# A change to a kernel

A Trainium2 kernel in Tile. Each change is traced through the code before it is run; then its result is given, and at the end why.

## The inputs

From the reference program:

~~~python
D_MODEL = 2048
BATCH = 1
SEQ = 256
DEPTH = 1
DEC_BATCH = 8
DEC_SEQ = 1
PAST_LEN = 256
PAGE_SIZE = 128
N_HEADS = 8
HEAD_DIM = 128
KV_HEADS = 2
HPG = N_HEADS // KV_HEADS
ATTN_DIM = N_HEADS * HEAD_DIM
KV_DIM = KV_HEADS * HEAD_DIM
POOL_DIM = D_MODEL - ATTN_DIM
POOL_WINDOWS = (2, 4, 8, 16)
POOL_GROUPS = len(POOL_WINDOWS)
POOL_GW = POOL_DIM // POOL_GROUPS
POOL_BUF = max(POOL_WINDOWS) - 1
N_BRANCH = 3
PROJ_DIM = ATTN_DIM + 2 * N_BRANCH * KV_DIM + N_BRANCH * N_HEADS + POOL_DIM
ROT_DIM = HEAD_DIM // 4
ROPE_THETA = 500000.0
CMP_LEN = 32
CMP_STRIDE = 16
CMP_HID = HEAD_DIM
SEL_BLOCK = 64
SEL_TOPK = 16
WINDOW = 512
WIN_QBLK = 128
SEL_QBLK = 64
D_FF = 4 * D_MODEL
EPS = 1e-6
SCALE = HEAD_DIM ** -0.5
FORCE_SCORE = 1e4
NEG_INF = -1e30
kernel_name = 'nsa_pool_hybrid_step'
_drawn_inputs = setup_inputs
def setup_inputs(seed: int = 0) -> dict:
    key = jax.random.key(seed)
    ks = jax.random.split(key, 24)
    f32 = jnp.float32
    nrm = lambda k, shape, scale: jax.random.normal(k, shape, f32) * scale
    gain = lambda k: 1.0 + 0.05 * jax.random.normal(k, (DEPTH, D_MODEL), f32)
    n_pages = PAST_LEN // PAGE_SIZE
    n_used = DEC_BATCH * n_pages
    n_phys = n_used + max(1, n_used // 4)
    wb = min(WINDOW, PAST_LEN)
    page_table = jax.random.permutation(ks[5], n_phys)[:n_used].reshape(DEC_BATCH, n_pages).astype(jnp.int32)
    return {
        'x_prompt': nrm(ks[0], (BATCH, SEQ, D_MODEL), 1.0),
        'x_sample': nrm(ks[1], (DEC_BATCH, DEC_SEQ, D_MODEL), 1.0),
        'cache_kv': nrm(ks[2], (DEPTH, n_phys, PAGE_SIZE, 4, KV_HEADS, HEAD_DIM), 1.0),
        'state_win_kv': nrm(ks[3], (DEPTH, DEC_BATCH, wb, 2, KV_HEADS, HEAD_DIM), 1.0),
        'state_pool': nrm(ks[4], (DEPTH, DEC_BATCH, POOL_BUF, POOL_DIM), 1.0),
        'page_table': page_table,
        'norm_mix_pre': gain(ks[6]),
        'w_in': nrm(ks[7], (DEPTH, D_MODEL, PROJ_DIM), D_MODEL ** -0.5),
        'cmp_pos_k': nrm(ks[8], (DEPTH, CMP_LEN, HEAD_DIM), 0.1),
        'cmp_w1_k': nrm(ks[9], (DEPTH, CMP_LEN * HEAD_DIM, CMP_HID), (CMP_LEN * HEAD_DIM) ** -0.5),
        'cmp_w2_k': nrm(ks[10], (DEPTH, CMP_HID, HEAD_DIM), CMP_HID ** -0.5),
        'cmp_pos_v': nrm(ks[11], (DEPTH, CMP_LEN, HEAD_DIM), 0.1),
        'cmp_w1_v': nrm(ks[12], (DEPTH, CMP_LEN * HEAD_DIM, CMP_HID), (CMP_LEN * HEAD_DIM) ** -0.5),
        'cmp_w2_v': nrm(ks[13], (DEPTH, CMP_HID, HEAD_DIM), CMP_HID ** -0.5),
        'pool_w': nrm(ks[14], (DEPTH, POOL_GROUPS, POOL_GW, POOL_GW), POOL_GW ** -0.5),
        'pool_scale': 0.5 + 0.1 * jax.random.normal(ks[15], (DEPTH, POOL_DIM), f32),
        'w_o': nrm(ks[16], (DEPTH, D_MODEL, D_MODEL), D_MODEL ** -0.5),
        'norm_mix_post': gain(ks[17]),
        'norm_mlp_pre': gain(ks[18]),
        'w_up': nrm(ks[19], (DEPTH, D_MODEL, D_FF), D_MODEL ** -0.5),
        'w_down': nrm(ks[20], (DEPTH, D_FF, D_MODEL), D_FF ** -0.5),
        'norm_mlp_post': gain(ks[21]),
    }
def setup_inputs(seed=0):
    import zlib
    import numpy as np
    out = dict(_drawn_inputs(seed))
    spreads = {}
    factors = {'cmp_pos_k': 8.0}
    for name, (base, spread) in spreads.items():
        noise = np.random.default_rng([zlib.crc32(name.encode()), seed]).standard_normal(out[name].shape)
        drawn = base * np.exp(spread * noise) if base else spread * noise
        out[name] = __import__('jax').numpy.asarray(drawn.astype(out[name].dtype))
    for name, factor in factors.items():
        out[name] = (out[name] * factor).astype(out[name].dtype)
    return out
~~~

## The kernel

This version passes the check below. Parts that the changes do not touch are left out, as marked.

~~~python
from contextlib import ExitStack
import numpy as np
import concourse.bass as bass
import concourse.tile as tile
from concourse import mybir
from concourse._compat import with_exitstack
F32 = mybir.dt.float32
F32R = mybir.dt.float32r
I32 = mybir.dt.int32
AF = mybir.ActivationFunctionType
ALU = mybir.AluOpType
AX = mybir.AxisListType
D = 2048
SEQ = 256
NB = 8
T = SEQ + NB
HD = 128
NH = 8
KT = D // 128
# ... lines 20 to 38 left out
NCST = _n
def _constants():
# ... lines 41 to 56 left out
    tq = np.arange(256).reshape(2, 128)
# ... lines 58 to 91 left out
def nsa_pool_step(ctx: ExitStack, tc: tile.TileContext, ins, outs):
# ... lines 93 to 95 left out
    (y_p, y_s, kv_p, kv_s, win_p, win_s, pool_p, pool_s) = outs
    ctx.enter_context(tc.manual_schedule())
    def pool(stack, name, bufs, side="left", **kw):
# ... lines 99 to 106 left out
    def pmain():
        return ps_main.tile([128, 512], F32, name="pm", tag="pm")
    def pmisc():
        return ps_misc.tile([128, 512], F32, name="px", tag="px")
    def pacc(tag):
        return ps_acc.tile([128, 512], F32, name="pa", tag=tag)
    cs = const.tile([128, NCST], F32, name="cs")
    def C(name, rows=128):
        o, w = _OFF[name]
        return cs[:rows, o:o + w]
# ... lines 117 to 119 left out
    tp = pool(tst, "tp", 2, side="right")
# ... lines 121 to 127 left out
    more = {"from": 0, "to": 0}
    def chunk(src, a, b):
        plan.append((src, a, b))
        return len(plan) - 1
    def dma_to(n):
        while done["dma"] < min(n, len(plan)):
            i = done["dma"]
            src, a, b = plan[i]
            raw = wp.tile([128, 2048], F32, name="raw", tag="raw")
            dst = raw[:, :a * b].rearrange("p (a b) -> p a b", a=a)
            if i == 0:
                for h in range(2):
                    s_ = slice(h * (a // 2), (h + 1) * (a // 2))
                    nc.sync.dma_start(dst[:, s_], src[:, s_])
            else:
# ... lines 143 to 149 stand in the diff
            _, a, b = plan[i]
            hw = a * b // 2
            r = raws[i][:, j * hw:(j + 1) * hw]
            h_ = done["conv"]
            if more["from"] <= h_ < more["to"]:
                t_ = more["tiles"][(h_ - more["from"]) // 2]
                o = 2048 * ((h_ - more["from"]) % 2)
                wh, wl = t_[:, o:o + hw], t_[:, o + 1024:o + 1024 + hw]
            else:
# ... lines 159 to 165 stand in the diff
                dma_to(i + 4)
    def mm3(out, wh, wl, xh, xl, first, last):
        nc.tensor.matmul(out, wh, xh, start=first, stop=False)
        nc.tensor.matmul(out, wh, xl, start=False, stop=False)
        nc.tensor.matmul(out, wl, xh, start=False, stop=last)
# ... lines 171 to 177 stand in the diff
            for h in range(2):
                if before:
                    before(2 * ci + h)
                hh = 2 * c + h
                conv_to(hh + 1)
                wh, wl = halves.pop(hh)
                for m in range(4):
                    s = slice(m * 128, (m + 1) * 128)
                    for k in range(2):
# ... lines 187 to 194 stand in the diff
    clock = {"now": 0, "n": 0}
    waiting = []
    def later(d, fn):
        waiting.append((clock["now"] + d, clock["n"], fn))
        clock["n"] += 1
    def tick():
        clock["now"] += 1
        due = sorted(w for w in waiting if w[0] <= clock["now"])
        waiting[:] = [w for w in waiting if w[0] > clock["now"]]
        for _, _, fn in due:
            fn()
    def flush():
        while waiting:
            tick()
    def run(main, fill=None, ratio=1.0):
        acc_ = 0.0
        for _ in main:
            tick()
            acc_ += ratio
            while fill is not None and acc_ >= 1.0:
                acc_ -= 1.0
                if next(fill, "end") == "end":
                    fill = None
    def idle(n):
        for _ in range(n):
            yield
    def chain(*gens):
        for g_ in gens:
            yield from g_
    def drain(gen):
        for _ in gen:
            pass
    def merge(a, b, na, nb):
        ea = eb = 0.0
        live = {"a": a, "b": b}
        while live:
            k = "a" if ("b" not in live or ("a" in live and ea / na <= eb / nb)) else "b"
            if next(live[k], "end") == "end":
                del live[k]
                continue
            if k == "a":
                ea += 1
            else:
                eb += 1
            yield
# ... lines 240 to 251 left out
    o_attn = [lin_plan(w_o, 0, 512 * q, list(range(8))) for q in range(4)]
    NFC = DFF // 128 // FFC
    ups, downs = [], []
# ... lines 255 to 286 left out
    ones = const.tile([128, 128], F32, name="ones")
# ... lines 288 to 333 left out
    def rstd_of(dst, src, v):
        a, b = v
        nc.vector.tensor_scalar(a, src, 1.0 / D, EPS, op0=ALU.mult, op1=ALU.add)
        nc.scalar.activation(b, a, AF.Sqrt)
        nc.vector.reciprocal(dst, b)
        nc.vector.scalar_tensor_tensor(b, dst, -0.5, dst, op0=ALU.mult, op1=ALU.mult)
        nc.vector.tensor_tensor(b, b, a, op=ALU.mult)
        nc.vector.scalar_tensor_tensor(dst, b, 1.5, dst, op0=ALU.add, op1=ALU.mult)
    rvs = const.tile([128, 2, 10], F32, name="rvs")
    def first_norm():
        nc.scalar.activation(xs_rows, xs_rows, AF.Square, accum_out=ss[:, 8:9])
        s2 = tp.tile([128, 3], F32, name="s2t", tag="s2t", bufs=1)
        nc.vector.memset(s2[:, 2:3], 1.0)
        yield
        pr2 = pmisc()
        nc.tensor.matmul(pr2[:8, 0:1], C("tok16"), ss[:, 8:9], start=True, stop=True)
        nc.vector.tensor_reduce(s2[:, 0:2], ss[:, 0:8].rearrange("p (i c) -> p i c", i=2), axis=AX.X, op=ALU.add)
        nc.vector.tensor_copy(s2[:8, 2:3], pr2[:8, 0:1])
        rstd_of(rtok, s2, (rvs[:, 0, 0:3], rvs[:, 1, 0:3]))
        nc.vector.tensor_scalar(nrtok, rtok, -1.0, None, op0=ALU.mult)
        dg = tp.tile([128, T], F32, name="dg", tag="hx", bufs=1)
        for i in range(3):
            w = 128 if i < 2 else NB
            nc.vector.tensor_scalar(dg[:, i * 128:i * 128 + w], ident[:, :w], rtok[:, i:i + 1], None, op0=ALU.mult)
        yield from idle(3)
        pr = pmisc()
        nc.tensor.matmul(pr[:, :T], ones, dg, start=True, stop=True)
# ... lines 361 to 363 left out
        nc.gpsimd.tensor_tensor(zc[:, 0:2, :], zc[:, 0:2, :], rB[:, None, :].to_broadcast([128, 2, T]), op=ALU.mult)
        nc.gpsimd.tensor_tensor(zc[:, 2:4, :], zc[:, 2:4, :], rB[:, None, :].to_broadcast([128, 2, T]), op=ALU.mult)
        yield
    zq = [zp.tile([128, 4, T], F32, name=f"zq{i}") for i in range(2)]
    zc = zp.tile([128, 4, T], F32, name="zc")
    kx = zp.tile([128, 2, 16 + T], F32, name="kx")
    zvs = zp.tile([128, 2, T], F32, name="zvs")
    zw = zp.tile([128, 4, T], F32, name="zw")
    def z_evac(dst):
        def f(m, ps):
            nc.vector.tensor_tensor(dst(m), ps[:, :T], rB, op=ALU.mult)
# ... lines 375 to 387 stand in the diff
            pages.append(nc.sync.value_load(pt_i[0:1, j:j + 1], min_val=0, max_val=cache.shape[1] - 1))
    def page_rows(dst, b, page, slot):
        nc.sync.dma_start(dst, cache[0, bass.ds(pages[2 * b + page], 1), :, slot].rearrange("o p g d -> p (o g d)"))
    gw = tp.tile([128, KT, 32], F32, name="gw", tag="gw", bufs=1)
    G = const.tile([128, 3, 24], F32, name="G")
    def gates():
        nc.vector.tensor_tensor(gw, gw, g1[:, :, None].to_broadcast([128, KT, 32]), op=ALU.mult)
# ... lines 395 to 401 left out
        gT = tp.tile([128, T], F32, name="gT", tag="sm", bufs=2)
        nc.vector.tensor_copy(gT, pgt[:, :T])
        yield
        for i, (a, n) in enumerate(((0, 128), (128, 128), (256, 8))):
# ... lines 406 to 408 left out
            nc.vector.tensor_scalar(G[:n, i, :], G[:n, i, :], 1.0, None, op0=ALU.add)
# ... lines 410 to 412 left out
    vcR = zp.tile([128, 2, 128], F32, name="vcR")
    vcP = zp.tile([16, 2, 128], F32, name="vcP")
    def split(dst_h, dst_l, src):
        nc.scalar.activation(dst_h, src, AF.Copy)
        nc.vector.tensor_tensor(dst_l, src, dst_h.bitcast(F32), op=ALU.subtract)
    def cmp_tiles():
# ... lines 419 to 446 stand in the diff
                    o = g * 256 + page * 128
                    nc.tensor.transpose(pp[:, o:o + 128], rows[:, page, g * 128:(g + 1) * 128], ident)
            o = [r[:, :, 0:256].rearrange("p r (g x) -> p g x r", g=2)[:, :, 16 * b:16 * b + 16, :] for r in (Rh, Rl)]
            split(o[0], o[1], pp.rearrange("p (g x r) -> p g x r", g=2, r=16))
            yield
    def cmp_prompt(Rh, Rl, zt):
        for g in range(2):
            c0 = 256 + 16 * g
            o = [r[:, :, c0:c0 + 16].rearrange("p r c -> p c r") for r in (Rh, Rl)]
            split(o[0], o[1], zc[:, zt + g, 0:SEQ].rearrange("p (c r) -> p c r", r=16))
            yield
    def cmp_hidden(chunks, Rh, Rl, res):
        ph = pacc("pP")
        for c in range(2):
            for h in range(2):
                hh = 2 * chunks[c] + h
                conv_to(hh + 1)
                wh, wl = halves.pop(hh)
                s = slice(c, c + NCOL)
                for k in range(8):
                    i = 8 * h + k
                    mm3(ph[:, :NCOL], wh[:, k, :], wl[:, k, :], Rh[:, i, s], Rl[:, i, s],
                        c == 0 and i == 0, c == 1 and i == 15)
                    if k == 1:
                        conv_to(hh + 2)
                    if k % 2:
                        yield
        res.append(ph)
    def cmp_out(slot, w2s, ph):
        hx = tp.tile([128, 288], F32, name="hx", tag="hx", bufs=1)
        hu = tp.tile([128, 288], F32, name="hu", tag="hu", bufs=1)
        pb = tp.tile([128, 1], F32, name="pb", tag="pb", bufs=1)
        nc.vector.tensor_copy(pb, ph[:, 288:289])
        nc.vector.tensor_scalar(hx, ph[:, :288], pb, None, op0=ALU.add)
# ... lines 481 to 512 left out
    def v_rows():
        tiles = [zvs[:, 0, :], zvs[:, 1, :], zw[:, 2, :], zw[:, 3, :]]
        for i in range(3):
            n, s = (128, slice(i * 128, (i + 1) * 128)) if i < 2 else (8, slice(SEQ, T))
            pp = pmisc()
            for m in range(4):
                nc.tensor.transpose(pp[:n, m * 128:(m + 1) * 128], tiles[m][:, s], ident)
            dst = vrows[:, i] if i < 2 else vnew
            nc.vector.tensor_copy(dst, pp[:n].rearrange("p (a d) -> p a d", a=4))
            if i < 2:
                nc.gpsimd.dma_start(kv_p[0, 0, s, 3], dst[:, 0:2, :])
                nc.gpsimd.dma_start(win_p[0, 0, s, 1], dst[:, 2:4, :])
            else:
                nc.gpsimd.dma_start(kv_s[0, :, 0, 3], dst[:, 0:2, :])
                nc.gpsimd.dma_start(win_s[0, :, 255, 1], dst[:, 2:4, :])
            yield
    def k_rows(stage):
        for which in range(2):
            if which == 0:
                tiles = [zc[:, m, :] for m in range(4)]
            else:
                tiles = [kx[:, 0, 16:], kx[:, 1, 16:], zw[:, 0, :], zw[:, 1, :]]
            for i in range(3):
                n, s = (128, slice(i * 128, (i + 1) * 128)) if i < 2 else (8, slice(SEQ, T))
                pp = pmisc()
# ... lines 538 to 560 stand in the diff
    def pool_diff(u, q):
        for cc in range(2):
            c = 2 * q + cc
            w = POOLW[c]
            uu = u[:, 2 * cc:2 * cc + 2, :]
            cur, sh = uu, 1
            while sh < w:
                nxt = tp.tile([128, 2, 272], F32, name="nxt", tag="sm", bufs=2)
                lo = 2 * sh - 1
                nc.gpsimd.tensor_tensor(nxt[:, :, lo:272], cur[:, :, lo:272], cur[:, :, lo - sh:272 - sh], op=ALU.add)
# ... lines 571 to 577 left out
            d = tp.tile([128, 2, T], F32, name="d", tag="d", bufs=1)
            nc.vector.scalar_tensor_tensor(d[:, :, SEQ:T], uu[:, :, 272:272 + NB], 1.0 / w - 1.0,
                                           pu[:, :16].rearrange("p (k b) -> p k b", k=2), op0=ALU.mult, op1=ALU.add)
            yield
            nc.vector.scalar_tensor_tensor(d[:, :, 0:SEQ], cur[:, :, 16:272], 1.0 / w, uu[:, :, 16:272],
                                           op0=ALU.mult, op1=ALU.subtract)
            nc.vector.tensor_tensor(d[:, :, 0:16], cur[:, :, 16:32],
                                    C("inv")[:, None, 16 * c:16 * c + 16].to_broadcast([128, 2, 16]), op=ALU.mult)
            nc.vector.tensor_tensor(d[:, :, 0:16], d[:, :, 0:16], uu[:, :, 16:32], op=ALU.subtract)
            dh = tp.tile([128, 2, T], F32R, name="dh", tag="s2", bufs=5)
            dl = tp.tile([128, 2, T], F32R, name="dl", tag="s2", bufs=5)
            split(dh, dl, d)
            dpart[c] = (dh, dl)
            yield
        pp = pmisc()
        for m in range(4):
            nc.tensor.transpose(pp[:23, m * 128:(m + 1) * 128], u[:, m, 16 + 241:16 + T], ident)
        so = tp.tile([128, 512], F32, name="so", tag="d", bufs=1)[:23]
        nc.vector.tensor_copy(so, pp[:23])
        nc.gpsimd.dma_start(pool_p[0, 0, :, q * 512:(q + 1) * 512], so[0:15])
        nc.gpsimd.dma_start(pool_s[0, :, 14, q * 512:(q + 1) * 512], so[15:23])
        yield
    def pool_map(ch, q):
        for cc in range(2):
            c = 2 * q + cc
            hh = 2 * ch + cc
            conv_to(hh + 1)
            wh, wl = halves.pop(hh)
            dh, dl = dpart[c]
            for e in range(2):
                ps = pmain()
                for k in range(2):
                    s = slice(e * 128, (e + 1) * 128)
                    mm3(ps[:, :T], wh[:, k, s], wl[:, k, s], dh[:, k, :], dl[:, k, :], k == 0, k == 1)
                j = 2 * c + e
                def evac(j=j, ps=ps):
                    nc.scalar.activation(cc_hi[:, 8 + j, :], ps[:, :T], AF.Copy, scale=gsc[:, j:j + 1])
                    nc.vector.scalar_tensor_tensor(cc_lo[:, 8 + j, :], ps[:, :T], gsc[:, j:j + 1],
                                                   cc_hi[:, 8 + j, :].bitcast(F32), op0=ALU.mult, op1=ALU.subtract)
                later(1, evac)
                if e == 0:
                    conv_to(hh + 2)
                yield
    def scores(g, i, st):
        w = 128 * (i + 1)
        qs = slice(i * 128, (i + 1) * 128)
        mask = C("mk1") if i else C("mk0")
        eS = ap1.tile([128, 4, 272], F32, name="eS", tag="es", bufs=4)[:, :, :16 + w]
        den = ap1.tile([128, 12], F32, name="den", tag="den")
        nmx = ap1.tile([128, 12], F32, name="nmx", tag="nmx")
        st.update(eS=eS, den=den)
        def expo(e, j):
            s4 = slice(4 * j, 4 * j + 4)
            nc.vector.tensor_reduce(nmx[:, s4], e, axis=AX.X, op=ALU.max, negate=True)
# ... lines 632 to 646 stand in the diff
                st.update(eW=eW)
            hb = min(4, 512 // width)
            hb = 2 if hb == 3 else hb
            for h0 in range(0, 4, hb):
                pS = pmisc()
                pv = pS[:, :hb * width].rearrange("p (h k) -> p h k", h=hb)
                for h in range(hb):
                    nc.tensor.matmul(pv[:, h, :], zq[g][:, h0 + h, qs], kmat, start=True, stop=True)
                nc.vector.tensor_tensor(e[:, h0:h0 + hb, :], pv, mk[:, None, :].to_broadcast([128, hb, width]),
# ... lines 656 to 664 stand in the diff
                yield
        yield from idle(3 if i else 1)
        nc.vector.tensor_reduce(den[:, 0:4], eS[:, :, 0:16], axis=AX.X, op=ALU.add)
        nc.vector.tensor_scalar(den, den, 1e-30, None, op0=ALU.max)
        nc.vector.reciprocal(den, den)
        nc.vector.tensor_tensor(den.rearrange("p (b h) -> p b h", b=3), den.rearrange("p (b h) -> p b h", b=3),
                                G[:, i, 12 * g:12 * g + 12].rearrange("p (h b) -> p b h", b=3), op=ALU.mult)
        for j, e in enumerate((eS[:, :, 0:16], eS[:, :, 16:], eW)):
            eng = nc.gpsimd if j == 2 else nc.vector
            eng.tensor_tensor(e, e, den[:, 4 * j:4 * j + 4, None].to_broadcast([128, 4, e.shape[2]]), op=ALU.mult)
        yield from idle(2)
    def values(g, i, st):
        qs = slice(i * 128, (i + 1) * 128)
        eS, eW = st["eS"], st["eW"]
        parts = [(eS[:, :, 0:16], 16, vcP[:, g, :])]
        for k in range(i + 1):
            parts.append((eS[:, :, 16 + 128 * k:144 + 128 * k], 128, vrows[:, k, g, :]))
        for k in range(i + 1):
            parts.append((eW[:, :, 128 * k:128 * k + 128], 128, vrows[:, k, 2 + g, :]))
        po = pacc("pP")
        n = len(parts)
        pend = None
        def pv(j, pT):
            _, kw, lhsT = parts[j]
            nc.tensor.matmul(po, lhsT, pT[:kw], start=j == 0, stop=j == n - 1)
        for j, (e, kw, _) in enumerate(parts):
            pp = pmisc()
            for h in range(4):
                nc.tensor.transpose(pp[:kw, h * 128:(h + 1) * 128], e[:, h, :], ident)
            pT = ap1.tile([128, 512], F32, name="pT", tag="pT", bufs=4)
            nc.scalar.activation(pT[:kw], pp[:kw], AF.Copy)
            yield
            if pend is not None:
                pv(*pend)
                yield
# ... lines 700 to 706 stand in the diff
        for i in range(2):
            st = {}
            a = scores(g, i, st)
# ... lines 710 to 716 stand in the diff
        def load():
            n, b = divmod(len(loaded), NB)
            if n == 0:
                r = ap.tile([128, 4, 256], F32, name="rows", tag="rows", bufs=3)
                for page in range(2):
                    page_rows(r[:, page, :], b, page, 2)
                nc.sync.dma_start(r[:, 2:4, :], st_win[0, b, :, 0].rearrange("(c p) g d -> p c (g d)", p=128))
                loaded.append(r)
            elif n < 3:
                c = n - 1
                r = ap.tile([128, 4, 256], F32, name="rows", tag="rows", bufs=3)
                for k in range(2):
                    page_rows(r[:, 2 * k, :], b + k, c, 3)
                    nc.sync.dma_start(r[:, 2 * k + 1, :],
                                      st_win[0, b + k, c * 128:(c + 1) * 128, 1].rearrange("p g d -> p (g d)"))
                loaded.extend((r, r))
        for _ in range(2):
            load()
        qs = ap.tile([128, 64], F32, name="qs", tag="qs", bufs=1)
        for g in range(2):
            nc.vector.tensor_copy(qs[:, 32 * g:32 * g + 32].rearrange("p (b h) -> p b h", b=8),
                                  zq[g][:, :, SEQ:T].rearrange("p h b -> p b h"))
        nc.vector.tensor_copy(qm.rearrange("p g (b c) -> p g b c", c=36)[:, :, :, 0:4],
                              qs.rearrange("p (g b h) -> p g b h", g=2, b=8))
# ... lines 741 to 743 left out
        nc.vector.tensor_tensor(gr[:, 0, :], pw_[:, :24], C("gsel"), op=ALU.mult)
        nc.vector.tensor_tensor(gr[:, 1, :], pw_[:, :24], C("gselc"), op=ALU.mult)
        gs = ap.tile([128, 2], F32, name="gs", tag="gs", bufs=1)
        nc.vector.tensor_reduce(gs, gr, axis=AX.X, op=ALU.add)
# ... lines 748 to 758 left out
        pS = pmisc()
# ... lines 760 to 764 left out
        pS = pacc("pS")
# ... lines 766 to 771 left out
        for b in range(NB):
            load()
            r = loaded[b]
            for br in range(2):
                pp = pmisc()
# ... lines 777 to 789 left out
            if b == 1:
                pp = pmisc()
                for i in range(2):
                    nc.tensor.transpose(pp[:, i * 64:(i + 1) * 64], ec[:, i * 128:(i + 1) * 128], ident[:64, :64])
                ect = ap.tile([128, 2, 64], F32, name="ect", tag="ect", bufs=1)
                nc.vector.tensor_copy(ect, pp[:, :128].rearrange("p (a r) -> p a r", a=2))
# ... lines 796 to 805 left out
        for br in range(2):
            for g in range(2):
                p0 = 32 * (2 * br + g)
                nc.tensor.matmul(pN[p0:p0 + 32, 0:8], qs[:, 32 * g:32 * g + 32],
                                 zw[:, g, SEQ:T] if br else kx[:, g, 16 + SEQ:], start=True, stop=True)
        es = ap.tile([128, T], F32, name="es_s", tag="es_s", bufs=1)
        nc.scalar.activation(es[:, 0:256], pS[:, 0:256], AF.Copy)
        nc.vector.tensor_tensor(es[:, 256:T], pN[:, 0:8], C("smask"), op=ALU.add)
        yield
        yield from soft(es, 128, 0)
        yield from idle(2)
        pp = pmisc()
        for c in range(2):
            nc.tensor.transpose(pp[:, c * 128:(c + 1) * 128], es[:, c * 128:(c + 1) * 128], ident)
        nc.tensor.transpose(pp[:8, 256:384], es[:, 256:T], ident)
        pts = ap1.tile([128, 384], F32, name="pts", tag="pT", bufs=4)
        nc.vector.tensor_copy(pts[:, 0:256], pp[:, 0:256])
# ... lines 823 to 828 stand in the diff
            yield
            for b in range(NB):
                if b % 2 == 0:
                    load()
                r = loaded[NB * (1 + c) + b]
                for br in range(2):
# ... lines 835 to 850 left out
        split(cc_hi[:, 0:8, SEQ:T], cc_lo[:, 0:8, SEQ:T], pf[:, :64].rearrange("p (h b) -> p h b", h=8))
        yield
    u = [None, None]
    def u_tile(q):
        def f(m):
            if m == 0:
                u[q] = tp.tile([128, 4, 16 + T], F32, name="u", tag="u", bufs=1)
# ... lines 858 to 862 left out
            x_transposes(h + 2)
            x_parts(h + 2)
        if h in (2, 4, 6, 7):
            x_squares((h - 1) // 2)
    def start_loads():
        load_pages()
# ... lines 869 to 874 stand in the diff
    def rope_quantum(v):
        rope(v)
        yield
    run(linear(z_kvc, h_hi, h_lo, raw_evac, before=z_first), chain(idle(20), start_loads()), 1.0)
    R = cmp_tiles()
    fill = chain(first_norm(), rope_quantum(zc[:32, 0:2, :]), cmp_rows(0, pes[0], *R), cmp_prompt(*R, 0))
    run(linear(z_kvs, h_hi, h_lo, z_evac(lambda m: kx[:, m, 16:] if m < 2 else zvs[:, m - 2, :])), fill, 0.95)
    drain(fill)
    rope(kx[:32, :, 16:])
    res = []
    run(cmp_hidden(ck, *R, res))
    R = cmp_tiles()
    fill = chain(cmp_out(0, w2t[0], res[0]), cmp_rows(1, pes[1], *R), cmp_prompt(*R, 2), gates())
    run(linear(z_kvw, h_hi, h_lo, z_evac(lambda m: zw[:, m, :])), fill, 0.75)
    rope(zw[:32, 0:2, :])
    fill = chain(fill, v_rows())
    run(linear(z_u0, h_hi, h_lo, z_evac(u_tile(0))), fill, 0.6)
    drain(fill)
    res = []
    run(cmp_hidden(cv, *R, res))
    cc_hi = big.tile([128, KT, T], F32R, name="cc_hi", tag="C0")
    cc_lo = big.tile([128, KT, T], F32R, name="cc_lo", tag="C1")
    fill = chain(cmp_out(1, w2t[1], res[0]), pool_diff(u[0], 0))
    run(linear(z_u1, h_hi, h_lo, z_evac(u_tile(1))), fill, 0.85)
    drain(fill)
    run(pool_map(p_0, 0))
    fill = chain(idle(2), pool_diff(u[1], 1))
# ... lines 902 to 916 stand in the diff
    ap = pool(ast, "ap", 2, side="right")
    qm = ap.tile([128, 2, 288], F32, name="qm", tag="qm", bufs=1)
# ... lines 919 to 924 stand in the diff
        return f
    def last_values():
        yield from carry.pop()
    fill = merge(chain(fill, prompt_attn(1), last_values()), sample_attn(), 54, 56)
    run(chain(*[linear(o_pool[q], cc_hi, cc_lo, o_first(q)) for q in range(4)]), fill, 1.6)
    drain(fill)
    nc.scalar.activation(warm[:, 0:1], warm[:, 1:2], AF.Sqrt)
    ast.close()
    tq = pool(ctx, "tq", 3)
# ... lines 934 to 936 left out
    def new_acc(tag):
        a = tq.tile([128, T], F32, name="acc", tag=tag, bufs=1)
        nc.gpsimd.memset(a, 0.0)
        return a
    def square(src):
        sq = tq.tile([128, T], F32, name="sq", tag="sq", bufs=4)
        nc.scalar.activation(sq, src, AF.Square)
        return sq
    def accumulate(a, sq):
        nc.gpsimd.tensor_tensor(a, a, sq, op=ALU.add)
    acc0, acc1 = new_acc("acc0"), new_acc("acc1")
    last = {"sq": []}
    def o_evac(q):
        def f(m, ps):
            j = 4 * q + m
            nc.vector.tensor_tensor(mT[:, j, :], mT[:, j, :], ps[:, :T], op=ALU.add)
            def sq():
                t_ = square(mT[:, j, :])
                if j < KT - 3:
                    later(1, lambda: accumulate(acc0, t_))
                else:
# ... lines 958 to 992 stand in the diff
    rB2 = pr2[:, :T]
    steps = {}
    def h2_step(s):
        if s < KT:
            t_ = tq.tile([128, T], F32, name="t_", tag="t_")
            nc.vector.scalar_tensor_tensor(t_, mT[:, s, :], g2[:, s:s + 1], rB2, op0=ALU.mult, op1=ALU.mult)
            eng = nc.vector if s < 2 or s % 2 else nc.gpsimd
            eng.tensor_tensor(xT[:, s, :], xT[:, s, :], t_, op=ALU.add)
        k = s - 1
        if 0 <= k < KT:
            nc.scalar.activation(h2h[:, k, :], xT[:, k, :], AF.Copy, scale=g3[:, k:k + 1])
            steps[k] = square(xT[:, k, :])
        k = s - 2
        if 0 <= k < KT:
            nc.vector.scalar_tensor_tensor(h2l[:, k, :], xT[:, k, :], g3[:, k:k + 1],
                                           h2h[:, k, :].bitcast(F32), op0=ALU.mult, op1=ALU.subtract)
            accumulate(acc1, steps.pop(k))
    m2 = mp.tile([128, KT, T], F32, name="m2", tag="M")
    rB3 = const.tile([128, T], F32, name="rB3", tag="rB")
    def h2_before(j):
        if j == 0:
            for s_ in range(6):
                h2_step(s_)
        for s_ in (2 * j + 6, 2 * j + 7):
# ... lines 1017 to 1023 stand in the diff
    def y_rows():
        yp = pool(ctx, "yp", 1, side="right")
        rows["y"] = yp.tile([128, 2, D], F32, name="yrow")
        rows["o"] = yp.tile([128, 2, D], F32, name="orow")
        for kt in range(0, KT, 2):
            pp = pmisc()
            for k in range(2):
                for i in range(2):
                    nc.tensor.transpose(pp[:, i * 256 + k * 128:i * 256 + (k + 1) * 128],
                                        xT[:, kt + k, i * 128:(i + 1) * 128], ident)
            nc.vector.tensor_copy(rows["y"][:, :, kt * 128:(kt + 2) * 128], pp.rearrange("p (i c) -> p i c", i=2))
            yield
    def shift_rows():
        n = 255 * 512 // 16
        for b in range(NB):
            o = [bass.AP(tensor=t.tensor, offset=t.offset + (b * 256 + r0) * 512, ap=[[n, 16], [1, n]])
                 for t, r0 in ((win_s, 0), (st_win, 1))]
# ... lines 1041 to 1048 left out
    def out_rows():
        while True:
            if todo:
                j = todo.pop(0)
                pp = pmisc()
                for i in range(2):
                    nc.tensor.transpose(pp[:, i * 128:(i + 1) * 128], m2[:, j, i * 128:(i + 1) * 128], ident)
                nc.scalar.activation(rows["o"][:, :, j * 128:(j + 1) * 128],
                                     pp[:, :256].rearrange("p (i c) -> p i c", i=2), AF.Copy)
            yield
    for fc in range(NFC):
        ah = big.tile([128, FFC, T], F32R, name="ah", tag="C0")
        al = big.tile([128, FFC, T], F32R, name="al", tag="C1")
        def a_evac(q):
            def f(m, ps):
                j = 4 * q + m
                t_ = tq.tile([128, T], F32, name="t_", tag="t_")
                nc.vector.scalar_tensor_tensor(t_, ps[:, :T], 0.0, rB3, op0=ALU.max, op1=ALU.mult)
                def parts():
                    sq = square(t_)
                    nc.scalar.activation(ah[:, j, :], sq, AF.Copy)
                    later(1, lambda: nc.vector.tensor_tensor(al[:, j, :], sq, ah[:, j, :].bitcast(F32),
                                                             op=ALU.subtract))
                later(1, parts)
            return f
        fill = None
        for q in range(FFC // 4):
            first = fc == 0 and q == 0
            if first:
                fill = chain(idle(25), second_norm())
            if fc == 0 and q == 1:
                fill = y_rows()
            if fc == 1 and q == 0:
                fill = shift_rows()
            run(linear(ups[fc][q], h2h, h2l, a_evac(q), before=h2_before if first else None), fill,
                1.0 if first else 0.26)
        if fc == LAST:
            acc2 = new_acc("acc0")
            last["sq"] = []
        def d_evac(q):
            def f(m, ps):
# ... lines 1090 to 1093 left out
                nc.vector.tensor_tensor(m2[:, j, :], m2[:, j, :], ps[:, :T], op=ALU.add)
                if fc == LAST:
                    def sq():
# ... lines 1097 to 1099 left out
                        else:
                            last["sq"].append(t_)
                        def gain():
                            nc.vector.tensor_scalar(m2[:, j, :], m2[:, j, :], g4[:, j:j + 1], None, op0=ALU.mult)
                            later(2, lambda: todo.append(j))
                        later(1, gain)
                    later(1, sq)
            return f
        rows_fill = out_rows()
        for q in range(4):
            run(linear(downs[fc][q], ah, al, d_evac(q)), rows_fill if fc == LAST else fill, 0.3)
            if q == 0:
                flush()
    flush()
    pr = pacc("pP")
    parts = (acc2, *last["sq"])
# ... lines 1116 to 1128 left out
    pp = pmisc()
# ... lines 1130 to 1149 left out
def kernel(**inputs):
# ... lines 1151 to 1154 left out
    for name in _INS:
        a = np.ascontiguousarray(inputs[name])
        arrays[f"in_{name}"] = a
        ins.append(nc.dram_tensor(f"in_{name}", a.shape, mybir.dt.from_np(a.dtype), kind="ExternalInput").ap())
    arrays["in_const"] = _constants()
    ins.append(nc.dram_tensor("in_const", (128, NCST), F32, kind="ExternalInput").ap())
    for i, shape in enumerate(_OUTS):
        outs.append(nc.dram_tensor(f"out_{i}", shape, F32, kind="ExternalOutput").ap())
# ... lines 1163 to 1166 left out
~~~

## The check

Each version is built for the chip and then run in the instruction-level simulator with its race detector on. The run must end, and the outputs must be finite and agree with the reference within bounds. A version can fail by a data race, a semaphore race, a deadlock, NaN or inf, wrong values, a read of memory that it has not written, or a refusal by the build. The simulator fills memory that was never written with NaN and refuses most reads of bytes that still belong to an earlier tile. Tile gives a tile its slot at its first write; tiles of one tag take their slots in the order in which the code first writes them, while other ready work may be reordered; a deadlock over slots is found when the kernel is built.

## Change 1, to the kernel above

~~~diff
--- before.py
+++ after.py
@@ -143,7 +143,7 @@
                 nc.sync.dma_start(dst, src)
             raws[i] = raw
             done["dma"] += 1
-    def conv_to(h):
+    def conv_to(h, held=None):
         while done["conv"] <= min(h, 2 * len(plan) - 1):
             i, j = divmod(done["conv"], 2)
             dma_to(i + 1)
@@ -159,7 +159,12 @@
                 wh = wp.tile([128, 1024], F32R, name="wh", tag="wh")[:, :hw]
                 wl = wp.tile([128, 1024], F32R, name="wl", tag="wl")[:, :hw]
             nc.scalar.activation(wh, r, AF.Copy)
-            nc.vector.tensor_tensor(wl, r, wh.bitcast(F32), op=ALU.subtract)
+            def low(wl=wl, r=r, wh=wh):
+                nc.vector.tensor_tensor(wl, r, wh.bitcast(F32), op=ALU.subtract)
+            if held is None:
+                low()
+            else:
+                held.append(low)
             halves[done["conv"]] = (wh.rearrange("p (a b) -> p a b", b=b), wl.rearrange("p (a b) -> p a b", b=b))
             done["conv"] += 1
             if j == 1:
@@ -171,7 +176,7 @@
     def lin_plan(w, row0, col0, order):
         return [(chunk(w[0, row0 + k * 128:row0 + k * 128 + 512, col0:col0 + 512].rearrange("(k p) f -> p k f", p=128),
                        4, 512), k) for k in order[::4]]
-    def linear(chunks, xh, xl, evac, before=None, ahead=True):
+    def linear(chunks, xh, xl, evac, before=None, held=None):
         ps = [pmain() for _ in range(4)]
         n = len(chunks)
         for ci, (c, k0) in enumerate(chunks):
@@ -187,8 +192,8 @@
                         kk = k0 + 2 * h + k
                         mm3(ps[m][:, :T], wh[:, k, s], wl[:, k, s], xh[:, kk, :], xl[:, kk, :],
                             ci == 0 and h == 0 and k == 0, ci == n - 1 and h == 1 and k == 1)
-                    if m == 0 and (ahead or ci < n - 1 or h == 0):
-                        conv_to(hh + 2)
+                    if m == 0:
+                        conv_to(hh + 2, held if ci == n - 1 and h == 1 else None)
                     if ci == n - 1 and h == 1:
                         evac(m, ps[m])
                     yield
@@ -375,13 +380,13 @@
         return f
     half_swap = list(range(16, 32)) + list(range(16))
     cosb, sinb = C("cos", 32), C("sin", 32)
-    def rope(v, sw=None):
+    def rope(v, sw=None, eng=nc.gpsimd):
         if sw is None:
             sw = tp.tile([128, 2, T], F32, name="sw", tag="sm", bufs=2)[:32]
         nc.vector.stream_shuffle(sw, v, half_swap)
-        nc.gpsimd.tensor_tensor(sw, sw, sinb[:, None, :].to_broadcast([32, 2, T]), op=ALU.mult)
+        eng.tensor_tensor(sw, sw, sinb[:, None, :].to_broadcast([32, 2, T]), op=ALU.mult)
         nc.vector.tensor_tensor(v, v, cosb[:, None, :].to_broadcast([32, 2, T]), op=ALU.mult)
-        nc.gpsimd.tensor_tensor(v, v, sw, op=ALU.add)
+        eng.tensor_tensor(v, v, sw, op=ALU.add)
     pages = []
     def load_pages():
         for j in range(16):
@@ -419,28 +424,28 @@
         Rh = big.tile([128, 16, RC], F32R, name="Rh", tag="C0")
         Rl = big.tile([128, 16, RC], F32R, name="Rl", tag="C1")
         return Rh, Rl
+    cmp_loaded = ([], [])
+    def cmp_load(slot):
+        b = len(cmp_loaded[slot])
+        if b < NB:
+            rows = tp.tile([128, 2, 256], F32, name="rows", tag="s2", bufs=5)
+            for page in range(2):
+                page_rows(rows[:, page, :], b, page, slot)
+            cmp_loaded[slot].append(rows)
     def cmp_rows(slot, pe, Rh, Rl):
         nc.gpsimd.memset(Rh[:, :, NCOL:RC].bitcast(F32), 0.0)
         nc.gpsimd.memset(Rl[:, :, NCOL:RC].bitcast(F32), 0.0)
-        loaded = []
-        def load():
-            b = len(loaded)
-            if b < NB:
-                rows = tp.tile([128, 2, 256], F32, name="rows", tag="s2", bufs=5)
-                for page in range(2):
-                    page_rows(rows[:, page, :], b, page, slot)
-                loaded.append(rows)
-        for _ in range(4):
-            load()
-        yield from idle(6)
+        while len(cmp_loaded[slot]) < 4:
+            cmp_load(slot)
+        yield from idle(6 if slot else 2)
         pp = pmisc()
         nc.tensor.transpose(pp[:, :32], pe, ident[:32, :32])
         o = [r[:, :, 288:290].rearrange("p r h -> p h r") for r in (Rh, Rl)]
         split(o[0], o[1], pp[:, :32].rearrange("p (h r) -> p h r", h=2))
         yield
         for b in range(NB):
-            load()
-            rows = loaded[b]
+            cmp_load(slot)
+            rows = cmp_loaded[slot][b]
             pp = pmisc()
             for g in range(2):
                 for page in range(2):
@@ -538,23 +543,20 @@
                 for m in range(4):
                     nc.tensor.transpose(pp[:n, m * 128:(m + 1) * 128], tiles[m][:, s], ident)
                 so = stage()
-                if i == 1:
-                    nc.vector.tensor_copy(so[:n], pp[:n])
-                else:
-                    nc.scalar.activation(so[:n], pp[:n], AF.Copy)
+                nc.scalar.activation(so[:n], pp[:n], AF.Copy)
                 v = so[:n].rearrange("p (s g d) -> p s g d", s=2, g=2)
                 if i < 2:
                     if which == 0:
-                        nc.gpsimd.dma_start(kv_p[0, 0, s, 0:2], v)
+                        nc.sync.dma_start(kv_p[0, 0, s, 0:2], v)
                     else:
-                        nc.gpsimd.dma_start(kv_p[0, 0, s, 2], v[:, 0])
-                        nc.gpsimd.dma_start(win_p[0, 0, s, 0], v[:, 1])
+                        nc.sync.dma_start(kv_p[0, 0, s, 2], v[:, 0])
+                        nc.sync.dma_start(win_p[0, 0, s, 0], v[:, 1])
                 else:
                     if which == 0:
-                        nc.gpsimd.dma_start(kv_s[0, :, 0, 0:2], v)
+                        nc.sync.dma_start(kv_s[0, :, 0, 0:2], v)
                     else:
-                        nc.gpsimd.dma_start(kv_s[0, :, 0, 2], v[:, 0])
-                        nc.gpsimd.dma_start(win_s[0, :, 255, 0], v[:, 1])
+                        nc.sync.dma_start(kv_s[0, :, 0, 2], v[:, 0])
+                        nc.sync.dma_start(win_s[0, :, 255, 0], v[:, 1])
                 yield
     sp = tp.tile([128, 1024], F32, name="sp", tag="sp", bufs=1)
     dpart = {}
@@ -632,15 +634,15 @@
             nc.vector.tensor_scalar(nmx[:, s4], nmx[:, s4], 1e29, SCALE if j else 1.0, op0=ALU.min, op1=ALU.mult)
             if j == 0:
                 nc.vector.tensor_tensor(e, e, nmx[:, s4, None].to_broadcast([128, 4, 16]), op=ALU.add)
-            def ex():
+            def ex(part):
                 if j == 0:
                     nc.scalar.activation(e, e, AF.Exp, scale=SCALE)
                     return
-                for h in range(4):
+                for h in (2 * part, 2 * part + 1):
                     c = 4 * j + h
                     nc.scalar.activation(e[:, h, :], e[:, h, :], AF.Exp, bias=nmx[:, c:c + 1], scale=SCALE,
                                          accum_out=den[:, c:c + 1])
-            return ex
+            return [lambda: ex(0), lambda: ex(1)][:2 if j else 1]
         for e, kmat, width, mk in ((eS, kx[:, g, 0:16 + w], 16 + w, mask), (None, zw[:, g, 0:w], w, mask[:, 16:])):
             if e is None:
                 e = eW = ap1.tile([128, 4, 256], F32, name="eW", tag="es", bufs=4)[:, :, :w]
@@ -656,9 +658,9 @@
                                         op=ALU.add)
                 yield
             if e is eS:
-                fs = [expo(e[:, :, 0:16], 0), expo(e[:, :, 16:], 1)]
+                fs = expo(e[:, :, 0:16], 0) + expo(e[:, :, 16:], 1)
             else:
-                fs = [expo(e, 2)]
+                fs = expo(e, 2)
             yield
             for f in fs:
                 f()
@@ -700,7 +702,9 @@
             pend = (j, pT)
         pv(*pend)
         o = po.rearrange("p (h t) -> p h t", h=4)
-        split(cc_hi[:, 4 * g:4 * g + 4, qs], cc_lo[:, 4 * g:4 * g + 4, qs], o)
+        nc.vector.tensor_copy(cc_hi[:, 4 * g:4 * g + 4, qs], o)
+        nc.vector.tensor_tensor(cc_lo[:, 4 * g:4 * g + 4, qs], o, cc_hi[:, 4 * g:4 * g + 4, qs].bitcast(F32),
+                                op=ALU.subtract)
         yield
     carry = []
     def prompt_attn(g):
@@ -710,7 +714,7 @@
             if not carry:
                 yield from a
             else:
-                yield from merge(a, carry.pop(), 14 if i else 10, 10 if not i else 6)
+                yield from merge(a if i else chain(idle(5), a), carry.pop(), 16, 12 if not i else 7)
             carry.append(values(g, i, st))
     def sample_attn():
         loaded = []
@@ -823,6 +827,8 @@
         nc.vector.tensor_copy(pts[:8, 256:384], pp[:8, 256:384])
         ptn = pts[:8, 256:384]
         po = pacc("pS")
+        load()
+        load()
         for c in range(2):
             nc.vector.tensor_copy(ptm.rearrange("p a (b c) -> p a b c", c=36)[:, :, :, 0:4],
                                   pts[:, c * 128:(c + 1) * 128].rearrange("p (a b h) -> p a b h", a=4, b=8))
@@ -869,6 +875,8 @@
         nc.gpsimd.memset(gw, 0.0)
         nc.sync.dma_start(gw[:, :, 0:24], w_in[0, :, 2560:2584].rearrange("(k p) f -> p k f", p=128))
         nc.sync.dma_start(sp[:120], st_pool.rearrange("o b j c -> (o b j) c"))
+        for _ in range(4):
+            cmp_load(0)
         yield
     def raw_evac(m, ps):
         nc.vector.tensor_copy(zc[:, m, :], ps[:, :T])
@@ -902,15 +910,13 @@
     run(linear(z_q0, h_hi, h_lo, z_evac(lambda m: zq[0][:, m, :])), fill, 0.5)
     drain(fill)
     run(pool_map(p_1, 1))
-    for k in range(2):
-        rope(zq[0][:32, 2 * k:2 * k + 2, :])
+    rope(zq[0][:32, 0:2, :], eng=nc.vector)
+    rope(zq[0][:32, 2:4, :])
     flush()
     tst.close()
     ap1 = pool(ast, "ap1", 2, side="right")
-    fill = chain(idle(4), prompt_attn(0))
+    fill = chain(idle(7), prompt_attn(0))
     run(linear(z_q1, h_hi, h_lo, z_evac(lambda m: zq[1][:, m, :])), fill, 1.4)
-    for k in range(2):
-        rope(zq[1][:32, 2 * k:2 * k + 2, :], ap1.tile([128, 2, T], F32, name="sw", tag="sw", bufs=1)[:32])
     hst.close()
     mp = pool(ctx, "mp", 1)
     mT = mp.tile([128, KT, T], F32, name="mT", tag="M")
@@ -919,6 +925,8 @@
     nc.gpsimd.memset(qm, 0.0)
     ptm = ap.tile([128, 4, 288], F32, name="ptm", tag="ptm", bufs=1)
     nc.gpsimd.memset(ptm, 0.0)
+    for k, eng in enumerate((nc.vector, nc.gpsimd)):
+        rope(zq[1][:32, 2 * k:2 * k + 2, :], ap.tile([128, 2, T], F32, name="sw", tag="sw", bufs=1)[:32], eng)
     def o_first(q):
         def f(m, ps):
             nc.scalar.activation(mT[:, 4 * q + m, :], ps[:, :T], AF.Copy)
@@ -958,35 +966,50 @@
                     last["sq"].append(t_)
             later(1, sq)
         return f
-    def feature_norm(parts, b1, b2):
-        for i, a in enumerate((0, 128, T - 128)):
+    def feature_norm(parts, banks, b2, gap=0):
+        cols = [b[:, i:i + 1] for i, b in enumerate(banks)]
+        if len(banks) > 1:
             for k, p in enumerate(parts):
-                nc.tensor.matmul(b1[:, i:i + 1], p[:, a:a + 128], ones[:, 0:1], start=k == 0, stop=k == len(parts) - 1)
+                for o, a in zip(cols, (0, 128, T - 128)):
+                    nc.tensor.matmul(o, p[:, a:a + 128], ones[:, 0:1], start=k == 0, stop=k == len(parts) - 1)
+        else:
+            cols = [banks[0][:, i:i + 1] for i in range(3)]
+            for o, a in zip(cols, (0, 128, T - 128)):
+                for k, p in enumerate(parts):
+                    nc.tensor.matmul(o, p[:, a:a + 128], ones[:, 0:1], start=k == 0, stop=k == len(parts) - 1)
         r = tq.tile([128, 3], F32, name="r", tag="r3")
-        rstd_of(r, b1[:, 0:3], (rvs[:, 0, 0:3], rvs[:, 1, 0:3]))
+        if len(banks) > 1:
+            r0 = tq.tile([128, 3], F32, name="r0", tag="r3")
+            for i, o in enumerate(cols):
+                nc.vector.tensor_copy(r0[:, i:i + 1], o)
+            rstd_of(r, r0, (rvs[:, 0, 0:3], rvs[:, 1, 0:3]))
+        else:
+            rstd_of(r, banks[0][:, 0:3], (rvs[:, 0, 0:3], rvs[:, 1, 0:3]))
         dg = tq.tile([128, T], F32, name="t_", tag="t_")
         for i in range(3):
             w = 128 if i < 2 else NB
             nc.vector.tensor_scalar(dg[:, i * 128:i * 128 + w], ident[:, 128 - w:], r[:, i:i + 1], None, op0=ALU.mult)
         yield
+        yield from idle(gap)
         nc.tensor.matmul(b2[:, :T], ones, dg, start=True, stop=True)
         yield
-    run(chain(*[linear(o_attn[q], cc_hi, cc_lo, o_evac(q), ahead=q < 3) for q in range(4)]))
-    more["from"] = 2 * ups[0][0][0][0] + 3
+    held = []
+    run(chain(*[linear(o_attn[q], cc_hi, cc_lo, o_evac(q), held=held if q == 3 else None) for q in range(4)]))
+    more["from"] = 2 * ups[0][0][0][0] + 2
     more["to"] = more["from"] + 4
     more["tiles"] = [big.tile([128, 4096], F32R, name=f"xc{i}", tag=f"C{i}") for i in range(2)]
     fill = k_rows(lambda: tq.tile([128, 2, T], F32, name="so", tag="so").rearrange("p a b -> p (a b)")[:, :512])
+    flush()
+    for low in held:
+        low()
     next(fill)
-    tick()
     next(fill)
-    flush()
-    conv_to(more["from"])
     pr2 = pacc("pP")
-    norm = feature_norm((acc0, *last["sq"]), pacc("pS"), pr2)
+    norm = feature_norm((acc0, *last["sq"]), [pmain() for _ in range(3)], pr2)
     next(norm)
     next(fill)
     next(fill)
-    conv_to(more["from"] + 2)
+    conv_to(more["from"])
     drain(norm)
     drain(fill)
     zst.close()
@@ -1017,7 +1040,7 @@
             h2_step(s_)
     def second_norm():
         p2 = pacc("pP")
-        yield from feature_norm((acc1,), pacc("pS"), p2)
+        yield from feature_norm((acc1,), [pacc("pS")], p2, 4)
         nc.vector.tensor_copy(rB3, p2[:, :T])
         yield
     rows = {}
~~~

### Trace

1. The hunks, in order.
- `conv_to(h, held=None)`: the low-part subtract (`wl` from `r` and `wh`) can go into a list. It touches tags raw, wh and wl.
- `linear`: `ahead` becomes `held`, used for the last half only.
- `rope`: gains an `eng` operand for its sin multiply and final add.
- `cmp_load`/`cmp_loaded`: page loads (tag "s2", bufs=5) can start before `cmp_rows`; its idle changes.
- `k_rows`: all copies on ScalarE, DMAs on the sync queue.
- `scores`: exponentials are issued in two parts, `ex(0)` and `ex(1)`.
- `values`: the hi part is a VectorE copy; the merge weights change.
- `sample_attn`: two extra `load()` calls.
- `start_loads`: four `cmp_load(0)` calls.
- `rope` calls for zq: moved and given engines; `sw` comes from `ap`.
- `feature_norm`: takes `banks` and `gap`; the first call uses three `pmain` banks. `more["from"]` moves from U+3 to U+2.
- `second_norm`: one "pS" bank and gap 4.

2. `held`. Let U be the first half of `ups[0][0]`. In the last o_attn chunk, half 0 runs `conv_to(hh + 2)`, which converts U. Half 1 converts U+1 with `held`, so `wh` is written and `low` is queued. Could U+1 be multiplied before `low` runs? `for low in held: low()` stands after the `flush()` and before any ups `linear`, so `wl` of U+1 is written first. The default arguments `wl=wl, r=r, wh=wh` bind the right tiles. U+1 has j == 1, so `dma_to(i + 4)` is issued before `low` reads the raw tile. If that DMA wants the same slot, it waits on a VectorE read, and nothing printed between them needs the sync queue. No cycle shows. The bufs of `wp` are left out.

3. `more`. With from = U+2 and to = U+6, halves U+2 and U+3 use xc0 and U+4 and U+5 use xc1. Each half takes 1024 columns high and 1024 low at offset 0 or 2048, inside 4096. Does `ah` or `al`, on the same tags C0 and C1, get written too early? Their first write follows the evac in half U+7, after the matmuls of U+5. Closed.

4. `cmp_load`. Slot 0 has four loads in `start_loads`, then one more per b: at b=0 the fifth tile is loaded and rows 0 is read; at b=3 the eighth; from b=4 on, the guard `b < NB` stops it. Five bufs hold this. `load_pages()` precedes the loads in the same generator, so `pages` is filled. Slot 1 fills to four through the `while`. Closed.

5. `scores`. For j=0 the slice `[:2 if j else 1]` keeps only `ex(0)`, which does the whole compressed block. For j=1 and 2, parts 0 and 1 cover heads 0-1 and 2-3. The lambdas close over one `expo` call's own `ex`, `e` and `j`. All twelve `den` columns are still written. Closed.

6. `values` and `sample_attn`. The hi copy goes PSUM to SBUF on VectorE, and the subtract has one PSUM input (`o`), within the Trainium skill's limit of one tensor input from PSUM for VectorE. The two extra `load()` calls only move existing loads earlier: with n between 1 and 2 they fetch value rows through three slots whose earlier readers precede them in code. After the last pair n reaches 3 and `load` does nothing. Closed.

7. Three-bank norm. `linear` holds four `pmain` tiles, so three can exist. `cols` takes column i of bank i. Interleaved groups in separate banks do not clear each other's bits, which is what the Trainium skill's PSUM page asks for with `first_mm`. `r0` copies the three columns before `rstd_of`. The next `linear` takes banks after these. Closed.

8. `second_norm` with `gap` 4. The unchanged caller is `fill = chain(idle(25), second_norm())`, run at ratio 1.0 against the first ups `linear`. The contraction is D = 2048, sixteen k-tiles: four chunks, eight halves, four yields each, 32 main yields. `run` advances the fill once after each main yield.

9. Before the change: fill steps 1-25 idle; step 26 issues the column matmuls and `rstd_of`; step 27 `matmul(b2...)`; step 28 `tensor_copy(rB3, ...)`. In the last half, `evac(m, ps[m])` is called before main yields 29, 30, 31 and 32. So rB3 was written exactly one step before `evac(0)`.

10. After the change: step 26 is as before; steps 27, 28, 29 and 30 are the four yields of `yield from idle(gap)`; step 31 issues the b2 matmul; step 32 issues the copy into rB3. Fill step 28 is now still idle when `evac(0)` is traced. Does `evac` defer its read? `a_evac` directly issues `nc.vector.scalar_tensor_tensor(t_, ps[:, :T], 0.0, rB3, op0=ALU.max, op1=ALU.mult)`; only `parts` goes through `later`. So all four evacs (before yields 29 to 32) read rB3 ahead of its first write, which comes after yield 32.

11. Does anything else write rB3 earlier? It is `const.tile([128, T], F32, name="rB3", tag="rB")`, a new tile on the tag of rB, and its only printed writer is `second_norm`. Dependencies follow traced order, so a later write cannot be made to precede an earlier-traced read. A tile gets its slot at its first write; the read addresses a tile never written, on bytes that at most hold the older rB.

12. Could the count differ? The ups plan is in omitted lines, but `z_first` handles h up to 7, `h2_before` needs halves to reach s=17 at j=5, and h2h has KT = 16 k-tiles, all agreeing with eight halves. The old 25 + 3 = 28 fits the first evac at 29 exactly, which confirms the count.

13. Remaining: `rope` on VectorE with sin broadcast has all operands starting at partition 0. `sw` from `ap` is first written by `stream_shuffle`. The rope of zq[1] precedes `prompt_attn(1)`, which is run later with o_pool. `k_rows` DMAs cast nothing, so the sync queue is legal. No fault.

14. Forecast: the early reads of rB3 are certain on every schedule, since they are fixed by trace order. This should be met as a read of a tile not yet written or still holding the former rB. A report as wrong values or a build-time deadlock is less likely.

Verdict before the run: it reads memory that it has not written, or goes out of bounds (chance of passing: 4 in 100).

### Result

The version read memory that it had not written, or went out of bounds.

~~~text
RuntimeError: Attempt to read data for sbuf tensor rB3_4659 (id: 472) accessed memory that's potentially conflicting with
  - rB_165 (line 336, id: 31)
~~~

## Trying a fix

Step 10 found this fault: the message's `rB3_4659` (id 472) is the tile that the four evacs read before its first write, and `rB_165` (line 336, id 31) is the older tile holding those bytes. The lead-in has to give back the four steps that `gap` takes.

~~~diff
--- before.py
+++ after.py
@@ -1099,5 +1099,5 @@
             first = fc == 0 and q == 0
             if first:
-                fill = chain(idle(25), second_norm())
+                fill = chain(idle(21), second_norm())
             if fc == 0 and q == 1:
                 fill = y_rows()
~~~

With `idle(21)` the column matmuls come at fill step 22, the b2 matmul at 27 and the copy into `rB3` at 28, before `evac(0)`. The risk is `acc1`: step s = 17 of `h2_step` likely runs in `h2_before(5)`, before main yield 21, so the sum is complete one fill step early. The gap of 4 stays. A hidden later fault is possible, since the run stopped here. Chance of passing: 88 in 100.

The patched version passed the check.

The pass confirms that with `idle(21)` the first write of `rB3` precedes its reads. That is a cure of the order, though the patched version was not run on a chip. It starts `second_norm()` four fill steps earlier, giving up that much slack for `acc1`. The forecast's placing of s = 17 rests on the printed lines of `h2_before` and `linear`. Lowering `gap` from 4 to 0 would also put the copy at step 28.

## Why change 1 failed

Traced order fixes which read follows which write, and the stated check refuses bytes that belong to an earlier tile. Before the change, the copy at fill step 28 came just ahead of the first evac, a margin of a single step that no printed line enforces. A chip would be harmed too (not run): the evacs would scale by whatever the old slot holds.

The trace in hindsight. The forecast was right. Steps 8 to 11 decided it, and their counts hold on recount.

Step 6 is false in "whose earlier readers precede them in code". By the printed calls, 10 `rows` tiles exist before the two extra loads; with `bufs=3` the twelfth takes the slot of the ninth, whose readers, through `loaded[8]` and `loaded[9]`, come later. "n between 1 and 2" is loose: the lengths are 12 and 14, so n is 1 both times. The patched version keeps those loads and passed, so the wait for the slot did not deadlock.

Step 2 left the buffer count of `wp` open, and step 7 inferred that of `ps_main` from the four tiles that `linear` holds; the pass of the patched version gives neither count, but shows that neither makes the check fail. Step 1 is false for `zq[0]` where it says that the `rope` calls for zq are moved and that `sw` comes from `ap`: the calls for `zq[0]` stay where they were and take `sw` from `tp`, and only those for `zq[1]` move and use `ap`.

To carry over. When idle steps are added to a filler generator that produces a tile for the main generator, recount the filler step of the write against the main yield at which the first read is traced, whether the read is immediate or goes through `later`, and include the outer `idle` at the caller.
